# Gated forgetting and sliding-window attention, output projection, residual and layer norm

A Trainium2 kernel in raw Bass, and a series of changes to it. Each change is traced through the code, then its result is given.

The kernel projects 592 tokens into v, g, q and k tiles for sixteen head pairs, eight of forgetting attention and eight of sliding-window attention, and runs the attention of one pair beside the projections of the next. Every fp32 operand of the projections is split into a rounded part and a remainder (xh and xl, wh and wl), the scalar engine making the first and the vector engine the second. The gated results go to mixT, are split into mix_parts over the bytes of xh and xl, and are multiplied by the output weights in four column tiles, after which the vector engine adds the residual and normalises the rows. The GpSimd, scalar, vector and tensor engines walk the same list of stretches through `whole`, and counting semaphores such as projected, evacuated, mix_low, out_summed and residual order the engines. The sample tile packs 64 high and 64 low columns into one stationary operand, and join_sample with add_residual sums the two halves of its PSUM rows.

## The inputs

The reference program's inputs, by name, type and shape:

~~~text
x_prompt: float32 [1, 512, 2048]
x_sample: float32 [1, 64, 2048]
cache_fox_k: float32 [1, 1, 128, 16, 64]
cache_fox_v: float32 [1, 1, 128, 16, 64]
cache_fox_logf: float32 [1, 1, 128, 16]
cache_swa_k: float32 [1, 1, 128, 4, 64]
cache_swa_v: float32 [1, 1, 128, 4, 64]
meta_tokens: float32 [16, 2048]
w_in: float32 [1, 2048, 6672]
b_forget: float32 [1, 16]
swa_sinks: float32 [1, 16]
rel_bias: float32 [32, 16]
w_out: float32 [1, 2048, 2048]
ln_g: float32 [1, 2048]
ln_b: float32 [1, 2048]
~~~

## The kernel

This version passes the check below. Parts that the changes do not touch are left out, as marked.

~~~python
from contextlib import ExitStack
import numpy as np
import concourse.bass as bass
from concourse import mybir
F32 = mybir.dt.float32
F32R = mybir.dt.float32r
ALU = mybir.AluOpType
ACT = mybir.ActivationFunctionType
AX = mybir.AxisListType.X
P = 128
D_MODEL = 2048
SEQ, DEC_SEQ, PAST, N_META = 512, 64, 128, 16
HD, CHUNK = 64, 64
N_HEADS = 16
WINDOW = 128
N_BUCKETS, MAX_DISTANCE = 32, 128
SCALE = HD ** -0.5
ALPHA = 2.0 ** 0.25
LN_EPS = 1e-5
NEG = -1e30
KO = D_MODEL // P
TOK = N_META + SEQ + DEC_SEQ
NQ = SEQ + DEC_SEQ
NEW = N_META + SEQ
C_LEN = NEW + PAST + DEC_SEQ
C_SAMPLE = NEW
FOX_PAIRS = SWA_PAIRS = N_HEADS // 2
PAIRS = FOX_PAIRS + SWA_PAIRS
KV_SETS = FOX_PAIRS + 2
PROJ_TILES = 4 * FOX_PAIRS + 2 * 2 + 2 * SWA_PAIRS
NT = D_MODEL // 512
OUT_TILES = 4 * NT
W_TILES = PROJ_TILES + OUT_TILES
W_LEN = KO * P
X_PARTS = 8
MT = 5
REL = 384
STEPS = 8
GATES_AT = (2 * STEPS + 1, 2 * STEPS + 4, 2 * STEPS + 6, 3 * STEPS + 4)
GROUPS = 4
OUT_STEPS = KO * MT // GROUPS
TILE_STEPS = OUT_STEPS // 4
UNITS = [(index, head) for index in range(5) for head in range(2)]
QTILE = [3, 2, 1, 0, 4]
V_NEW, V_CACHE = 5, 6
# ... lines 46 to 54 left out
def bias_runs():
    buckets = [t5_bucket(i - 255) for i in range(REL)]
    cuts = [0] + [i for i in range(1, REL) if buckets[i] != buckets[i - 1]] + [REL]
    return [(a, b, buckets[a]) for a, b in zip(cuts, cuts[1:])]
class Fox:
    PIECES = 12
    @staticmethod
    def base(g):
        return 12 * g
    @staticmethod
    def first(u):
        return 2 * u if u < 2 else u + 2
    @staticmethod
    def keys(tile):
        return N_META + P * (tile + 1) if tile < 4 else PAST + DEC_SEQ
    @staticmethod
    def score_pieces(tile):
        return [(0, 272), (272, 528)] if tile == 3 else [(0, Fox.keys(tile))]
# ... lines 73 to 78 left out
class Swa:
    PIECES = 10
    @staticmethod
    def base(g):
        return 10 * g + 2 * FOX_PAIRS
    @staticmethod
    def first(u):
        return u
    @staticmethod
    def keys(tile):
        return {0: N_META + P, 4: PAST + DEC_SEQ}.get(tile, 2 * P)
    @staticmethod
    def score_pieces(tile):
        return [(0, Swa.keys(tile))]
# ... lines 93 to 99 left out
class Stretch:
    def __init__(self, tiles, n0, own=None, pair=None, kv=None, kind=None, g=None, kvs=None,
# ... lines 102 to 104 left out
        self.turn_before, self.keep, self.first, self.final = turn_before, keep, first, final
        self.steps = OUT_STEPS if final else STEPS * len(tiles)
        self.depth = 1 if final else 2
        if final:
            score, turn, value = [[u + c for u in range(10)] for c in (1, 3, 5)]
        elif self.steps >= 32:
            score, turn, value = [[2 * u + c for u in range(10)] for c in (1, 4, 7)]
        else:
            score, turn, value = [[min(u + c, self.steps - 1) for u in range(10)] for c in (1, 4, 7)]
        self.score_at, self.turn_at, self.value_at = score, turn, value
        self.out_at = None if kind is None or keep else value[-1] + 2
        self.before_at = 0 if final else 2
        self.v_at = None
# ... lines 118 to 120 left out
        self.end = max(self.steps, (self.out_at or 0) + 1)
    def at(self, plan, s):
        return [u for u in range(10) if self.kind and plan[u] == s]
    def bank(self, k, h):
        return 2 + h if self.first and k == 1 else h
    def score_bank(self, p):
        return 5 if self.final else 2 + p % 2
    def turn_bank(self, p):
        return 6 if self.final else 4 + p % 2
    def value_bank(self, u):
        return 7 if self.final else 6 + u % 2
    def heads_bank(self, part):
        return (6 if self.final else 4) + part
def build(nc, xT, w_all, w_ff, b_f, lf_cache, k_cache, v_cache, sinks, rel, keep_k, keep_v,
          x_p, x_s, ln_g, ln_b, y_p, y_s, fkT, fvT, lf_out, skT, svT, kept_k, kept_v):
    ctx = ExitStack()
    with ctx:
        place = [(nc.sbuf_base + 63) // 64 * 64]
        def sb(name, shape, dt, at=None):
            size = int(np.prod(shape[1:])) * 4
            if at is None:
                at = place[0]
                place[0] += (size + 31) // 32 * 32
            return nc.alloc_sbuf_tensor_at(name, shape, dt, offset=at)
        def sem(name):
            return ctx.enter_context(nc.semaphore(name))
        xh_at = place[0]
        xh = sb("xh", [P, KO, TOK], F32R)
        xl = sb("xl", [P, KO, TOK], F32R)
        mix_parts = sb("mix_parts", [P, KO, 2 * NQ], F32R, at=xh_at)
        LOW = SEQ + 2 * DEC_SEQ
        w_raw_at = place[0]
        w_raw = [sb(f"w_raw{i}", [P, W_LEN], F32) for i in range(2)]
        wh = [sb(f"wh{i}", [P, W_LEN], F32R) for i in range(2)]
        wl = [sb(f"wl{i}", [P, W_LEN], F32R) for i in range(2)]
        stage_at = place[0]
        x_raw = sb("x_raw", [P, KO, TOK], F32)
# ... lines 158 to 181 left out
        neg_max, total, recip = small[:, 0:5], small[:, 8:13], small[:, 16:21]
        sink_exp, sink_pair, neg_sink = small[:, 24:29], small[:, 32:34], small[:, 34:36]
        wff_parts = sb("wff_parts", [P, KO, 3, N_HEADS], F32R, at=cbc_at + TOK * 4)
        wff = o_nat[:, 0:2, :].rearrange("p a (b c) -> p (a b) c", c=N_HEADS)
        bias_rows, relT, lfc = pt[0:16, 0, 0:3, :], pt[0:16, 1, 0, 0:32], pt[0:16, 1, 1, :]
        bias_rows = bias_rows.rearrange("p a b -> p (a b)")
        z, e, u1, wk, az = (tb[0:16, i, :] for i in range(5))
        ones = cbc[0:16, 0, 0:TOK]
        lfT = kT[0:16, :]
        more_at, norm_at = attention_at, attention_at + 4 * 4 * W_LEN
        wh += [sb(f"wh{2 + i}", [P, W_LEN], F32R, at=more_at + 2 * i * 4 * W_LEN) for i in range(2)]
        wl += [sb(f"wl{2 + i}", [P, W_LEN], F32R, at=more_at + (2 * i + 1) * 4 * W_LEN) for i in range(2)]
        stats = sb("stats", [P, MT, NT, 6], F32, at=norm_at)
        moments = sb("moments", [P, MT, 2], F32, at=norm_at + 512)
        rstd = sb("rstd", [P, 2, MT], F32, at=norm_at + 576)
        eps = sb("eps", [P, 1], F32, at=norm_at + 640)
        sample_high = sb("sample_high", [P, 512], F32, at=norm_at + 704)
        gain = sb("gain", [P, D_MODEL], F32, at=w_raw_at)
        shift = sb("shift", [P, D_MODEL], F32, at=w_raw_at + 4 * W_LEN)
        ps = ctx.enter_context(nc.psum_tensor("ps", [P, 8, 512], F32))
        T_BANK, O_BANK = 4, 6
        c_rows = nc.dram_tensor("c_rows", [N_HEADS, C_LEN], F32, kind="Internal").ap()
        rel_rows = nc.dram_tensor("rel_rows", [N_HEADS, REL], F32, kind="Internal").ap()
        rel_copies = nc.dram_tensor("rel_copies", [N_HEADS, P, REL], F32, kind="Internal").ap()
        x_loaded = [sem(f"x_loaded{i}") for i in range(X_PARTS)]
        wff_loaded, small_loaded = sem("wff_loaded"), sem("small_loaded")
        wff_high, wff_low = sem("wff_high"), sem("wff_low")
        w_half_loaded = [sem(f"w_half_loaded{i}") for i in range(4)]
        w_loaded = [sem("w_loaded0"), sem("w_loaded1")]
        x_high, x_low = sem("x_high"), sem("x_low")
        w_high, w_low = sem("w_high"), sem("w_low")
        projected = [sem("projected0"), sem("projected1")]
        evacuated = [sem("evacuated0"), sem("evacuated1")]
        gates_joined = sem("gates_joined")
        gates_summed, gate_step, gate_exp = sem("gates_summed"), sem("gate_step"), sem("gate_exp")
        c_ready, c_stored, cq_turned, cq_ready = (sem(n) for n in ("c_ready", "c_stored", "cq_turned", "cq_ready"))
        lf_stored = sem("lf_stored")
        bias_made, bias_stored, bias_copied = sem("bias_made"), sem("bias_stored"), sem("bias_copied")
        constants, ones_made = sem("constants"), sem("ones_made")
        row_terms_loaded = sem("row_terms_loaded")
        k_cached, v_cached = sem("k_cached"), sem("v_cached")
        k_stored, v_stored, kept_stored = sem("k_stored"), sem("v_stored"), sem("kept_stored")
        pair_terms = sem("pair_terms")
        silu_tanh = sem("silu_tanh")
        scored, score_read, masked, max_ready = sem("scored"), sem("score_read"), sem("masked"), sem("max_ready")
        max_raw, exp_done, sink_done, total_done, recip_done = (
            sem(n) for n in ("max_raw", "exp_done", "sink_done", "total_done", "recip_done"))
        turned, turned_read = sem("turned"), sem("turned_read")
# ... lines 230 to 232 left out
        mix_high, mix_low = sem("mix_high"), sem("mix_low")
        rows_loaded, norm_loaded = sem("rows_loaded"), sem("norm_loaded")
        out_tile_done = sem("out_tile_done")
        out_summed, residual, stat_done = sem("out_summed"), sem("residual"), sem("stat_done")
        moments_ready, root_ready, rstd_ready, eps_ready, centred, normed = (
            sem(n) for n in ("moments_ready", "root_ready", "rstd_ready", "eps_ready", "centred", "normed"))
        sample_joined, sample_added = sem("sample_joined"), sem("sample_added")
        y_stored = sem("y_stored")
        pool_passed, pe_passed = sem("pool_passed"), sem("pe_passed")
        def whole(engine, run):
            run(Stretch("vgqk", 0, own=Fox, pair=0, kv=0, first=True))
            with engine.Fori(1, FOX_PAIRS) as g:
                run(Stretch("vgqk", 4 * g, own=Fox, pair=g, kv=g, kind=Fox, g=g - 1, kvs=g))
            for m in range(2):
                first, n0 = FOX_PAIRS + 4 * m, 4 * FOX_PAIRS + 10 * m
                run(Stretch("vgqk", n0, own=Swa, pair=first, kv=FOX_PAIRS + m, kind=Swa if m else Fox,
                            g=first - 1, kvs=FOX_PAIRS + m, turn_before=first - 2 if m else None, keep=True))
                with engine.Fori(first + 1, first + 4) as g:
                    run(Stretch("gq", 2 * g + (n0 + 2 - 2 * first), own=Swa, pair=g, kind=Swa, g=g - 1,
                                kvs=FOX_PAIRS + m + 1, turn_before=g - 2, keep=True))
            run(Stretch("", PROJ_TILES, kind=Swa, g=PAIRS - 1, kvs=KV_SETS, turn_before=PAIRS - 2, final=True))
        def span(kind_of_tile, h):
            if kind_of_tile in "kv":
                return h * (TOK // 2), TOK // 2
            return N_META + h * (NQ // 2), NQ // 2
        opening = [("x", 0), ("w", 0), ("w", 1), ("x", 1), ("x", 2), ("x", 3), ("w", 2), ("w", 3)]
        opening += [("x", i) for i in range(4, X_PARTS)]
        def x_part(i):
            return slice(i * KO // X_PARTS, (i + 1) * KO // X_PARTS)
        def w_part(i):
            return i % 2, slice(i // 2 * (W_LEN // 2), (i // 2 + 1) * (W_LEN // 2))
        def out_split(weights, s):
            t, r = divmod(s, TILE_STEPS)
            if r in (1, 3):
                weights(PROJ_TILES + t + 1, (t + 1) % 2, r // 2, out_free(0, t + 1) if t else None)
        def out_free(nt, q, back=2):
            before, a = divmod(q - back, 4)
            return (out_summed, MT * (nt + before + 1)) if a == 3 else (out_tile_done, 3 * (nt + before) + a + 1)
        def mixed_at(s):
            last = PAIRS - 1
            return [k for k in range(1, PAIRS) if s == (k - 1 if k < last else 16)]
        def last_bank(m):
            return (MT + m) % 8
        def row_range(m):
            return slice(0, P) if m < 4 else slice(P - DEC_SEQ, P)
        block = ctx.enter_context(nc.Block())
        @block.sync
        def _(sp):
            sp.dma_start(wff, w_ff).then_inc(wff_loaded, 16)
            for what, i in opening:
                if what == "x":
                    sp.dma_start(x_raw[:, x_part(i), :], xT[:, x_part(i), :]).then_inc(x_loaded[i], 16)
                else:
                    slot, a = w_part(i)
                    sp.dma_start(w_raw[slot][:, a], w_all[slot, :, a]).then_inc(w_half_loaded[i], 16)
                if what == "x" and i == 1:
                    for dst, src in ((bf[:], b_f), (lfc, lf_cache), (relT, rel),
                                     (sink[:], sinks.partition_broadcast(P))):
                        sp.dma_start(dst, src).then_inc(small_loaded, 16)
            def load_weights(n, slot, halves):
                sp.wait_ge(w_high, halves)
                sp.wait_ge(w_low, halves)
                sp.dma_start(w_raw[slot][:], w_all[bass.ds(n, 1)].rearrange("a p n -> p (a n)")
                             ).then_inc(w_loaded[slot], 16)
            load_weights(2, 0, 3)
            with sp.Fori(1, W_TILES // 2 - 1) as j:
# ... lines 299 to 301 left out
            for i, (dst, src) in enumerate(((gain, ln_g), (shift, ln_b))):
                sp.wait_ge(w_high, 2 * (W_TILES - 1 + i))
                sp.wait_ge(w_low, 2 * (W_TILES - 1 + i))
                sp.dma_start(dst[:], src.partition_broadcast(P)).then_inc(norm_loaded, 16)
            for m in range(MT):
                for half in range(2):
                    c = slice(half * (D_MODEL // 2), (half + 1) * (D_MODEL // 2))
                    sp.wait_ge(normed, 2 * m + half + 1)
                    out = y_p[m * P:(m + 1) * P, c] if m < 4 else y_s[:, c]
                    sp.dma_start(out, rows[row_range(m), m, c]).then_inc(y_stored, 16)
            sp.wait_ge(y_stored, 2 * 16 * MT)
        @block.gpsimd
        def _(pool):
            pool.dma_start(kept_k, keep_k).then_inc(kept_stored, 16)
            pool.dma_start(kept_v, keep_v).then_inc(kept_stored, 16)
            nc.gpsimd.memset(ident[:], 0.0).then_inc(constants, 1)
            nc.gpsimd.memset(causal[:], 0.0).then_inc(constants, 1)
            pool.wait_ge(constants, 2)
            nc.gpsimd.memset(bias[0:CHUNK, :, 3 * CHUNK:], NEG).then_inc(constants, 1)
# ... lines 321 to 340 left out
            def run(st):
                g, kv = st.pair, st.kv
                before = st.kind is not None
                if st.own is Swa and st.kind is Fox:
                    pool.dma_start(rel_copies, rel_rows.rearrange("h (o n) -> h o n", o=1)
                                   .broadcast_to([N_HEADS, P, REL])).then_inc(bias_copied, 16)
                    pool.wait_ge(bias_copied, 16)
                if kv is not None:
                    for h in range(2):
                        pool.wait_ge(evacuated[h], st.n0 + 1)
                    row = (kv if st.own is Fox else kv - FOX_PAIRS) * P
                    out = fvT if st.own is Fox else svT
                    pool.sem_inc(pool_passed, 1)
                    pool.dma_start(out[bass.ds(row, P), :], vT[:]).then_inc(v_stored, 16)
                if st.own is Fox:
                    pool.wait_ge(c_stored, 16)
                    if before:
                        pool.wait_ge(score_read, Fox.base(g))
                    pool.sem_inc(pool_passed, 1)
                    for head in range(2):
                        pool.dma_start(cbc[:, head, :], c_rows[bass.ds(2 * g + head, 1), :]
                                       .rearrange("a n -> (a n)").partition_broadcast(P)
                                       ).then_inc(row_terms_loaded, 16)
                if st.own is Swa:
                    pool.wait_ge(score_read, Swa.base(g))
                    pool.sem_inc(pool_passed, 1)
                    load_bias(g)
                if kv is not None:
                    if before:
                        pool.wait_ge(scored, st.kind.base(st.g) + st.kind.PIECES)
                    pool.sem_inc(pool_passed, 1)
                    pool.dma_start(kc[:], k_cache[bass.ds(kv, 1)].rearrange("a p n -> p (a n)")
                                   ).then_inc(k_cached, 16)
                    if before:
                        pool.wait_ge(valued, 10 * st.g + 10)
                    pool.sem_inc(pool_passed, 1)
                    pool.dma_start(v_nat[:, V_CACHE, :], v_cache[bass.ds(kv, 1)].rearrange("a p n -> p (a n)")
                                   ).then_inc(v_cached, 16)
                    for h in range(2):
                        pool.wait_ge(evacuated[h], st.n0 + len(st.tiles))
                    out = fkT if st.own is Fox else skT
                    pool.sem_inc(pool_passed, 1)
                    pool.dma_start(out[bass.ds(row, P), :], kT[:]).then_inc(k_stored, 16)
            whole(pool, run)
            for m in range(MT):
                if m in (0, 4):
                    last = -(-min(m + 4, MT) * D_MODEL // TOK) if m == 0 else KO
                    pool.wait_ge(mix_high, last)
                    pool.wait_ge(mix_low, last)
                src = x_p[m * P:(m + 1) * P, :] if m < 4 else x_s
                pool.dma_start(rows[row_range(m), m, :], src).then_inc(rows_loaded, 16)
            for s, n in ((v_stored, KV_SETS), (k_stored, KV_SETS), (kept_stored, 2), (lf_stored, 1)):
                pool.wait_ge(s, 16 * n)
        @block.scalar
        def _(act):
            def weights_high(n, slot, half, free=None):
                raw = slot % 2
                if half == 0:
                    act.wait_ge(w_loaded[raw], 8 * (n - raw))
                    if free is not None:
                        act.wait_ge(*free)
                a = half * (W_LEN // 2)
                nc.scalar.activation(wh[slot][:, a:a + W_LEN // 2], w_raw[raw][:, a:a + W_LEN // 2],
                                     ACT.Copy).then_inc(w_high, 1)
            def evacuate(st, k, h):
                tile, n = st.tiles[k], st.n0 + k
                act.wait_ge(projected[h], n + 1)
                first, width = span(tile, h)
                src = ps[:, st.bank(k, h), 0:width]
                if tile == "g":
                    nc.scalar.activation(g_tmp[:, h, :], src, ACT.Tanh, scale=0.5).then_inc(silu_tanh, 1)
                elif tile == "q":
                    nc.scalar.activation(qT[:, first - N_META:first - N_META + width], src, ACT.Copy,
                                         scale=SCALE).then_inc(evacuated[h], 1)
                else:
                    dst, stored = (kT, k_stored) if tile == "k" else (vT, v_stored)
                    if h == 0 and st.kind is not None:
                        act.wait_ge(stored, 16 * st.kv)
                    if h == 0 and st.first and tile == "k":
                        act.wait_ge(lf_stored, 16)
                    nc.scalar.activation(dst[:, first:first + width], src, ACT.Copy).then_inc(evacuated[h], 1)
            def probabilities(st, u):
                index, head = UNITS[u]
                tile, slot, n = QTILE[index], u % 5, 10 * st.g + u + 1
                q = P if tile < 4 else DEC_SEQ
                act.wait_ge(max_ready, n)
                t = tb[0:q, slot, 0:st.kind.keys(tile)]
                nc.scalar.activation(t, t, ACT.Exp, bias=neg_max[0:q, slot:slot + 1],
# ... lines 429 to 453 left out
            def normalize(st, u):
                index, head = UNITS[u]
                slot, n = u % 5, 10 * st.g + u + 1
                q = P if QTILE[index] < 4 else DEC_SEQ
                act.wait_ge(valued, n)
                act.wait_ge(recip_done, n)
                nc.scalar.activation(o_nat[0:q, index, HD * head:HD * head + HD], ps[0:q, st.value_bank(u), 0:HD],
                                     ACT.Copy, scale=recip[0:q, slot:slot + 1]).then_inc(value_read, 1)
            def opening_splits(st):
                act.wait_ge(wff_loaded, 16)
                nc.scalar.activation(wff_parts[:, :, 0, :], wff, ACT.Copy).then_inc(wff_high, 1)
                nc.scalar.activation(wff_parts[:, :, 1, :], wff, ACT.Copy).then_inc(wff_high, 1)
                for what, i in opening:
                    if what == "x":
                        act.wait_ge(x_loaded[i], 16)
                        nc.scalar.activation(xh[:, x_part(i), :], x_raw[:, x_part(i), :], ACT.Copy
                                             ).then_inc(x_high, 1)
                    else:
                        slot, a = w_part(i)
                        act.wait_ge(w_half_loaded[i], 16)
                        nc.scalar.activation(wh[slot][:, a], w_raw[slot][:, a], ACT.Copy).then_inc(w_high, 1)
                weights_high(2, 0, 0, (projected[1], 1))
                evacuate(st, 0, 0)
                evacuate(st, 0, 1)
                weights_high(2, 0, 1)
                evacuate(st, 1, 0)
            def gates(s):
                if s == GATES_AT[0]:
                    act.wait_ge(gates_summed, 1)
                    for h in range(2):
                        half = slice(h * (TOK // 2), (h + 1) * (TOK // 2))
                        ins = nc.scalar.activation(e[:, half], ps[32:48, O_BANK + h, 0:TOK // 2], ACT.Copy)
                    ins.then_inc(gates_joined, 1)
                    act.wait_ge(gate_step, 2)
                    nc.scalar.activation(e, az, ACT.Exp, scale=-1.0).then_inc(gate_exp, 1)
                elif s == GATES_AT[1]:
                    act.wait_ge(gate_step, 3)
                    nc.scalar.activation(az, u1, ACT.Ln).then_inc(gate_exp, 1)
            def mixed_high(ko):
                act.wait_ge(gated, 2 * ko + 2)
                nc.scalar.activation(mix_parts[:, ko, 0:NQ], mixT[:, ko, 0:NQ], ACT.Copy).then_inc(mix_high, 1)
            def run(st):
                if st.final:
                    mixed_high(0)
                if st.first:
                    opening_splits(st)
                for s in range(st.begin, st.end + 1):
                    k, r = divmod(s, STEPS)
                    if r == 4 and k < len(st.tiles):
                        evacuate(st, k, 0)
                    if r == 0 and 1 <= k <= len(st.tiles):
                        evacuate(st, k - 1, 1)
                    if k < len(st.tiles) and r in (1, 4):
                        n = st.n0 + k
                        weights_high(n + 1, (k + 1) % 2, r // 4,
                                     (projected[1], n))
                    if st.first and s in GATES_AT:
                        gates(s)
                    for u in st.at(st.score_at, s - 1):
                        probabilities(st, u)
                    for u in st.at(st.turn_at, s - 1):
                        keep_turned(st, u)
                    for u in st.at(st.value_at, s - 1):
                        normalize(st, u)
                    if st.final:
                        out_split(weights_high, s)
                        for ko in mixed_at(s):
                            mixed_high(ko)
            whole(act, run)
            def join_sample(nt, bank):
                act.wait_ge(out_summed, MT * (nt + 1))
                nc.scalar.activation(sample_high[P - DEC_SEQ:, :], ps[0:DEC_SEQ, bank, :], ACT.Copy
                                     ).then_inc(sample_joined, 1)
            act.wait_ge(k_stored, 16 * KV_SETS)
            act.wait_ge(v_stored, 16 * KV_SETS)
            with act.Fori(1, NT - 1) as nt:
                join_sample(nt - 1, MT - 1)
                for q in range(1, 5):
                    for half in range(2):
                        weights_high(PROJ_TILES + 4 * nt + q, q % 4, half, out_free(nt, q))
            for q in range(1, 4):
                for half in range(2):
                    weights_high(W_TILES - 4 + q, q, half, out_free(NT - 1, q, back=4))
            join_sample(NT - 2, MT - 1)
            act.wait_ge(eps_ready, 1)
            for m in range(MT):
                r = row_range(m)
                if m == MT - 1:
                    act.wait_ge(residual, MT * (NT - 1))
                    join_sample(NT - 1, last_bank(m))
                act.wait_ge(moments_ready, m + 1)
                nc.scalar.activation(rstd[r, 0, m:m + 1], moments[r, m, 1:2], ACT.Sqrt,
                                     bias=eps[r, :]).then_inc(root_ready, 1)
        @block.vector
        def _(dve):
            def weights_low(n, slot, half, free=None):
                dve.wait_ge(w_high, 2 * n + half + 1)
                a = slice(half * (W_LEN // 2), (half + 1) * (W_LEN // 2))
                nc.vector.tensor_tensor(wl[slot][:, a], w_raw[slot % 2][:, a], wh[slot][:, a].bitcast(F32),
                                        ALU.subtract).then_inc(w_low, 1)
            def silu(st, k, h):
                dve.wait_ge(silu_tanh, 2 * st.pair + h + 1)
                nc.vector.scalar_tensor_tensor(out=at_pair(st.pair, h * (NQ // 2), NQ // 2), in0=g_tmp[:, h, :],
                                               scalar=1.0, in1=ps[:, st.bank(k, h), 0:NQ // 2], op0=ALU.add,
                                               op1=ALU.mult).then_inc(evacuated[h], 1)
            def at_pair(g, first, width):
                return mixT[:, bass.ds(g, 1), first:first + width].rearrange("p a n -> p (a n)")
            def pair_constants(st):
# ... lines 562 to 565 left out
                else:
                    src = sink[:, bass.ds(2 * st.g - 2 * FOX_PAIRS, 2)]
                    nc.vector.tensor_copy(sink_pair, src).then_inc(pair_terms, 1)
                    nc.vector.tensor_scalar(neg_sink, src, -1.0, None, ALU.mult).then_inc(pair_terms, 1)
                dve.wait_ge(pair_terms, 2 * st.g + 2)
            def scores(st, u):
# ... lines 572 to 655 left out
            def gates(s):
                if s == GATES_AT[0]:
# ... lines 658 to 672 left out
                    dve.wait_ge(gate_step, 4)
                    nc.vector.reciprocal(wk, wk).then_inc(gate_step, 1)
                elif s == GATES_AT[1]:
                    dve.wait_ge(gate_step, 5)
                    nc.vector.tensor_tensor(wk, wk, e, ALU.mult).then_inc(gate_step, 1)
                    dve.wait_ge(gate_step, 6)
                    dve.wait_ge(gate_exp, 2)
                    nc.vector.tensor_tensor(wk, wk, az, ALU.mult).then_inc(gate_step, 1)
                    dve.wait_ge(gate_step, 7)
                    nc.vector.scalar_tensor_tensor(out=lfT, in0=z, scalar=0.0, in1=wk, op0=ALU.min,
                                                   op1=ALU.subtract).then_inc(gate_step, 1)
                    dve.wait_ge(gate_step, 8)
                    dve.wait_ge(ones_made, 1)
                    for i, (out, src, start) in enumerate((
# ... lines 687 to 691 left out
                        nc.vector.tensor_tensor_scan(out, ones[:, 0:n], src, start, ALU.mult,
                                                     ALU.add).then_inc(c_ready, 1)
                elif s == GATES_AT[2]:
                    bias_table()
                else:
                    dve.wait_ge(cq_turned, 1)
                    nc.vector.tensor_copy(cq[:, 0:4, :], ps[:, O_BANK, 0:64].rearrange("p (a b) -> p a b", b=16)
                                          ).then_inc(cq_ready, 1)
                    nc.vector.tensor_copy(cq[0:DEC_SEQ, 4, :], ps[0:DEC_SEQ, O_BANK, 64:80]).then_inc(cq_ready, 1)
                    dve.wait_ge(cq_ready, 2)
            def mixed_low(ko):
                dve.wait_ge(mix_high, ko + 1)
                for to, first, last in ((LOW, 0, SEQ), (NQ, SEQ, NQ)):
                    ins = nc.vector.tensor_tensor(mix_parts[:, ko, to:to + last - first], mixT[:, ko, first:last],
                                                  mix_parts[:, ko, first:last].bitcast(F32), ALU.subtract)
                ins.then_inc(mix_low, 1)
            def run(st):
                if st.final:
                    mixed_low(0)
                if st.kind:
                    pair_constants(st)
                if st.first:
                    opening_splits(st)
                for s in range(st.begin, st.end + 1):
                    k, r = divmod(s, STEPS)
                    if r == 4 and k < len(st.tiles) and st.tiles[k] == "g":
                        silu(st, k, 0)
                    if r == 0 and 1 <= k <= len(st.tiles) and st.tiles[k - 1] == "g":
                        silu(st, k - 1, 1)
                    if k < len(st.tiles) and r in (1, 4):
                        weights_low(st.n0 + k + 1, (k + 1) % 2, r // 4)
                    if st.first and s in GATES_AT:
                        gates(s)
                    for u in st.at(st.score_at, s):
                        scores(st, u)
                    for u in st.at(st.score_at, s - 2):
                        reciprocals(st, u)
                    if st.turn_before is not None and s == st.before_at:
                        gate_heads(st, st.turn_before)
                    if s == st.out_at:
                        gate_heads(st, st.g)
                    if s == st.v_at:
                        keep_values(st)
                    if st.final:
                        out_split(weights_low, s)
                        for ko in mixed_at(s):
                            mixed_low(ko)
            whole(dve, run)
            nc.vector.memset(eps[:], LN_EPS).then_inc(eps_ready, 1)
            def at_column_tile(m, nt):
                return rows[row_range(m), m, bass.ds(nt * 512, 512)]
            def add_residual(nt, m, bank):
                dve.wait_ge(out_summed, MT * nt + m + 1)
                row = at_column_tile(m, nt)
                if m == MT - 1:
                    dve.wait_ge(sample_joined, nt + 1)
                    high = sample_high[P - DEC_SEQ:, :]
                    nc.vector.tensor_tensor(high, high, ps[row_range(m), bank, :], ALU.add).then_inc(sample_added, 1)
                    dve.wait_ge(sample_added, nt + 1)
                    nc.vector.scalar_tensor_tensor(out=row, in0=row, scalar=ALPHA, in1=high, op0=ALU.mult,
                                                   op1=ALU.add).then_inc(residual, 1)
                    return
                nc.vector.scalar_tensor_tensor(out=row, in0=row, scalar=ALPHA, in1=ps[row_range(m), bank, :],
                                               op0=ALU.mult, op1=ALU.add).then_inc(residual, 1)
            def row_stats(nt, m):
                dve.wait_ge(residual, MT * nt + m + 1)
                out = stats[row_range(m), m, bass.ds(nt, 1), :].rearrange("p a b -> p (a b)")
                nc.vector.bn_stats(out, at_column_tile(m, nt)).then_inc(stat_done, 1)
            def split_low(t, slot):
                for half in range(2):
                    weights_low(PROJ_TILES + t, slot, half)
# ... lines 763 to 777 left out
            for m in range(MT):
                r = row_range(m)
                add_residual(NT - 1, m, last_bank(m))
                row_stats(NT - 1, m)
                dve.wait_ge(stat_done, MT * (NT - 1) + m + 1)
                nc.vector.bn_aggr(moments[r, m, :], stats[r, m, :, :].rearrange("p a b -> p (a b)")
                                  ).then_inc(moments_ready, 1)
# ... lines 785 to 788 left out
                for c in halves:
                    nc.vector.scalar_tensor_tensor(out=rows[r, m, c], in0=rows[r, m, c], scalar=moments[r, m, 0:1],
                                                   in1=gain[r, c], op0=ALU.subtract,
                                                   op1=ALU.mult).then_inc(centred, 1)
                dve.wait_ge(rstd_ready, m + 1)
                for i, c in enumerate(halves):
                    dve.wait_ge(centred, 2 * m + i + 1)
                    nc.vector.scalar_tensor_tensor(out=rows[r, m, c], in0=rows[r, m, c], scalar=rstd[r, 1, m:m + 1],
                                                   in1=shift[r, c], op0=ALU.mult, op1=ALU.add).then_inc(normed, 1)
        @block.tensor
        def _(pe):
            def project(st, k, h, quarter):
                n = st.n0 + k
                if quarter == 0:
                    pe.wait_ge(evacuated[h], 1 if st.first and k == 2 else n)
                if h == 0 and quarter % 2 == 0:
                    pe.wait_ge(w_low, 2 * n + quarter // 2 + 1)
                products(st, k, h, range(4 * quarter, 4 * quarter + 4))
            def products(st, k, h, chunks):
                first, width = span(st.tiles[k], h)
                for ko in chunks:
                    w = slice(ko * P, (ko + 1) * P)
                    for i, (a, b) in enumerate(((wh, xh), (wh, xl), (wl, xh))):
                        ins = nc.tensor.matmul(ps[:, st.bank(k, h), 0:width], a[k % 2][:, w],
                                               b[:, ko, first:first + width],
                                               start=(ko == 0 and i == 0), stop=(ko == KO - 1 and i == 2))
                    if ko == KO - 1:
                        ins.then_inc(projected[h], 1)
            def opening_products(st):
                pe.wait_ge(wff_low, 1)
                for i in range(X_PARTS):
                    pe.wait_ge(x_low, i + 1)
                    if i == X_PARTS - 1:
                        pe.wait_ge(constants, 6)
                    chunks = range(x_part(i).start, x_part(i).stop)
                    for ko in chunks:
                        w = wff_parts[:, ko, :, :].rearrange("p a b -> p (a b)")
                        for h in range(2):
                            half = slice(h * (TOK // 2), (h + 1) * (TOK // 2))
                            for x in (xh, xl):
                                ins = nc.tensor.matmul(ps[0:48, O_BANK + h, 0:TOK // 2], w, x[:, ko, half],
                                                       start=(ko == 0 and x is xh), stop=(ko == KO - 1 and x is xl))
                    if i == X_PARTS - 1:
                        ins.then_inc(gates_summed, 1)
                    for k in range(2):
                        if i % 4 == 0:
                            pe.wait_ge(w_low, 2 * (i // 4) + k + 1)
                        if k == 0 or i < X_PARTS - 2:
                            for h in range(2):
                                products(st, k, h, chunks)
                for h in range(2):
                    products(st, 1, h, range(x_part(X_PARTS - 2).start, KO))
            def turn_gates():
                pe.wait_ge(c_ready, 3)
                for index in range(5):
                    tile = QTILE[index]
                    first, q = (N_META + P * tile, P) if tile < 4 else (NEW + PAST, DEC_SEQ)
                    ins = nc.tensor.transpose(ps[0:q, O_BANK, 16 * index:16 * index + 16], cT[:, first:first + q],
                                              ident[0:16, 0:16])
                ins.then_inc(cq_turned, 1)
            def score(st, u):
                index, head = UNITS[u]
                tile, r = QTILE[index], slice(HD * head, HD * head + HD)
# ... lines 852 to 927 left out
                                               ((N_META + 3 * P, P), (NEW, DEC_SEQ)))):
                    for j, (first, w) in enumerate(blocks):
                        ins = nc.tensor.transpose(ps[0:w, T_BANK + bank, j * P:(j + 1) * P],
                                                  vT[:, first:first + w], ident[:])
                    ins.then_inc(v_turned, 1)
            def out_group(tile, slot, ko, m, bank):
                k4 = ko % 4
                w = slice(k4 * 512, (k4 + 1) * 512)
                if m == MT - 1:
                    both = mix_parts[:, ko, SEQ:LOW]
                    products = [(both, wh), (both, wl)]
                else:
                    high, low = (mix_parts[:, ko, a:a + P] for a in (m * P, LOW + m * P))
                    products = [(high, wh), (high, wl), (low, wh)]
                for i, (a, b) in enumerate(products):
                    ins = nc.tensor.matmul(ps[:, bank, :], a, b[slot][:, w], start=(ko == 0 and i == 0),
                                           stop=(ko == KO - 1 and i == len(products) - 1))
                return ins
            def out_chunk_waits(t, ko):
                if ko % 2 == 0:
                    pe.wait_ge(w_low, 2 * PROJ_TILES + 2 * t + ko % 4 // 2 + 1)
                pe.wait_ge(mix_low, ko + 1)
            def out_step(s):
                for i in range(GROUPS * s, GROUPS * (s + 1)):
# ... lines 952 to 955 left out
                    if ko == 0:
                        if m < 2:
                            pe.wait_ge(evacuated[m], PROJ_TILES)
                        else:
                            pe.wait_ge(score_read if m < 4 else turned_read, Swa.base(PAIRS - 1))
                    ins = out_group(t, t % 2, ko, m, m)
                    if ko == KO - 1:
                        ins.then_inc(out_summed, 1)
                    elif ko % 4 == 3 and m == MT - 1:
                        ins.then_inc(out_tile_done, 1)
            def run(st):
                if st.first:
                    opening_products(st)
                for s in range(st.begin, st.end):
                    k, r = divmod(s, STEPS)
                    for u in st.at(st.value_at, s):
                        values(st, u)
                    for u in st.at(st.turn_at, s):
                        turn(st, u)
                    for u in st.at(st.score_at, s):
                        score(st, u)
                    if st.turn_before is not None and s == st.before_at:
                        turn_heads(st, st.turn_before)
                    if s == st.out_at:
                        turn_heads(st, st.g)
                    if s == st.v_at:
                        turn_values(st)
                    if k < len(st.tiles):
                        project(st, k, r // 4, r % 4)
                    if st.first and s == GATES_AT[3]:
                        turn_gates()
                    if st.final:
                        out_step(s)
# ... lines 989 to 1014 left out
def kernel(x_prompt, x_sample, cache_fox_k, cache_fox_v, cache_fox_logf, cache_swa_k, cache_swa_v,
# ... lines 1016 to 1023 left out
    def columns(first, heads):
        return np.concatenate([np.arange(first + HD * h, first + HD * h + HD) for h in heads])
# ... lines 1026 to 1045 left out
    def cached_keys(c):
        return c.transpose(1, 2, 0).reshape(-1, P, PAST)
    def cached_values(c):
        return c.reshape(PAST, -1, P).transpose(1, 0, 2)
# ... lines 1050 to 1073 left out
    for name, a in arrays.items():
        ins[f"in_{name}"] = np.ascontiguousarray(a)
        args[name] = nc.dram_tensor(f"in_{name}", a.shape, F32, kind="ExternalInput").ap()
    for name, shape in outputs.items():
        args[name] = nc.dram_tensor(f"out_{name}", shape, F32, kind="ExternalOutput").ap()
# ... lines 1079 to 1081 left out
    def split(a, heads):
        a = a.T.reshape(1, 1, TOK, heads, HD)
        return a[:, :, :NEW], a[:, :, NEW:]
# ... lines 1085 to 1096 left out
~~~

## The check

Each version is built for the chip and then run in the instruction-level simulator with its race detector on. The run must end, and the outputs must be finite and agree with the reference within bounds. A version can fail by a data race (a PSUM bank conflict among them), a semaphore race, a deadlock, NaN or inf, wrong values, a read of memory that it has not written, or a refusal by the build. The simulator fills memory that was never written with NaN and refuses most reads of bytes that still belong to an earlier tile.

## Change 1, to the kernel above

~~~diff
--- before.py
+++ after.py
@@ -144,11 +144,8 @@
             return nc.alloc_sbuf_tensor_at(name, shape, dt, offset=at)
         def sem(name):
             return ctx.enter_context(nc.semaphore(name))
-        xh_at = place[0]
         xh = sb("xh", [P, KO, TOK], F32R)
         xl = sb("xl", [P, KO, TOK], F32R)
-        mix_parts = sb("mix_parts", [P, KO, 2 * NQ], F32R, at=xh_at)
-        LOW = SEQ + 2 * DEC_SEQ
         w_raw_at = place[0]
         w_raw = [sb(f"w_raw{i}", [P, W_LEN], F32) for i in range(2)]
         wh = [sb(f"wh{i}", [P, W_LEN], F32R) for i in range(2)]
@@ -195,7 +192,6 @@
         moments = sb("moments", [P, MT, 2], F32, at=norm_at + 512)
         rstd = sb("rstd", [P, 2, MT], F32, at=norm_at + 576)
         eps = sb("eps", [P, 1], F32, at=norm_at + 640)
-        sample_high = sb("sample_high", [P, 512], F32, at=norm_at + 704)
         gain = sb("gain", [P, D_MODEL], F32, at=w_raw_at)
         shift = sb("shift", [P, D_MODEL], F32, at=w_raw_at + 4 * W_LEN)
         ps = ctx.enter_context(nc.psum_tensor("ps", [P, 8, 512], F32))
@@ -236,7 +232,6 @@
         out_summed, residual, stat_done = sem("out_summed"), sem("residual"), sem("stat_done")
         moments_ready, root_ready, rstd_ready, eps_ready, centred, normed = (
             sem(n) for n in ("moments_ready", "root_ready", "rstd_ready", "eps_ready", "centred", "normed"))
-        sample_joined, sample_added = sem("sample_joined"), sem("sample_added")
         y_stored = sem("y_stored")
         pool_passed, pe_passed = sem("pool_passed"), sem("pe_passed")
         def whole(engine, run):
@@ -491,7 +486,7 @@
                     nc.scalar.activation(az, u1, ACT.Ln).then_inc(gate_exp, 1)
             def mixed_high(ko):
                 act.wait_ge(gated, 2 * ko + 2)
-                nc.scalar.activation(mix_parts[:, ko, 0:NQ], mixT[:, ko, 0:NQ], ACT.Copy).then_inc(mix_high, 1)
+                nc.scalar.activation(xh[:, ko, 0:NQ], mixT[:, ko, 0:NQ], ACT.Copy).then_inc(mix_high, 1)
             def run(st):
                 if st.final:
                     mixed_high(0)
@@ -520,27 +515,18 @@
                         for ko in mixed_at(s):
                             mixed_high(ko)
             whole(act, run)
-            def join_sample(nt, bank):
-                act.wait_ge(out_summed, MT * (nt + 1))
-                nc.scalar.activation(sample_high[P - DEC_SEQ:, :], ps[0:DEC_SEQ, bank, :], ACT.Copy
-                                     ).then_inc(sample_joined, 1)
             act.wait_ge(k_stored, 16 * KV_SETS)
             act.wait_ge(v_stored, 16 * KV_SETS)
             with act.Fori(1, NT - 1) as nt:
-                join_sample(nt - 1, MT - 1)
                 for q in range(1, 5):
                     for half in range(2):
                         weights_high(PROJ_TILES + 4 * nt + q, q % 4, half, out_free(nt, q))
             for q in range(1, 4):
                 for half in range(2):
                     weights_high(W_TILES - 4 + q, q, half, out_free(NT - 1, q, back=4))
-            join_sample(NT - 2, MT - 1)
             act.wait_ge(eps_ready, 1)
             for m in range(MT):
                 r = row_range(m)
-                if m == MT - 1:
-                    act.wait_ge(residual, MT * (NT - 1))
-                    join_sample(NT - 1, last_bank(m))
                 act.wait_ge(moments_ready, m + 1)
                 nc.scalar.activation(rstd[r, 0, m:m + 1], moments[r, m, 1:2], ACT.Sqrt,
                                      bias=eps[r, :]).then_inc(root_ready, 1)
@@ -701,10 +687,8 @@
                     dve.wait_ge(cq_ready, 2)
             def mixed_low(ko):
                 dve.wait_ge(mix_high, ko + 1)
-                for to, first, last in ((LOW, 0, SEQ), (NQ, SEQ, NQ)):
-                    ins = nc.vector.tensor_tensor(mix_parts[:, ko, to:to + last - first], mixT[:, ko, first:last],
-                                                  mix_parts[:, ko, first:last].bitcast(F32), ALU.subtract)
-                ins.then_inc(mix_low, 1)
+                nc.vector.tensor_tensor(xl[:, ko, 0:NQ], mixT[:, ko, 0:NQ], xh[:, ko, 0:NQ].bitcast(F32),
+                                        ALU.subtract).then_inc(mix_low, 1)
             def run(st):
                 if st.final:
                     mixed_low(0)
@@ -743,14 +727,6 @@
             def add_residual(nt, m, bank):
                 dve.wait_ge(out_summed, MT * nt + m + 1)
                 row = at_column_tile(m, nt)
-                if m == MT - 1:
-                    dve.wait_ge(sample_joined, nt + 1)
-                    high = sample_high[P - DEC_SEQ:, :]
-                    nc.vector.tensor_tensor(high, high, ps[row_range(m), bank, :], ALU.add).then_inc(sample_added, 1)
-                    dve.wait_ge(sample_added, nt + 1)
-                    nc.vector.scalar_tensor_tensor(out=row, in0=row, scalar=ALPHA, in1=high, op0=ALU.mult,
-                                                   op1=ALU.add).then_inc(residual, 1)
-                    return
                 nc.vector.scalar_tensor_tensor(out=row, in0=row, scalar=ALPHA, in1=ps[row_range(m), bank, :],
                                                op0=ALU.mult, op1=ALU.add).then_inc(residual, 1)
             def row_stats(nt, m):
@@ -840,6 +816,7 @@
                     products(st, 1, h, range(x_part(X_PARTS - 2).start, KO))
             def turn_gates():
                 pe.wait_ge(c_ready, 3)
+                pe.wait_ge(constants, 6)
                 for index in range(5):
                     tile = QTILE[index]
                     first, q = (N_META + P * tile, P) if tile < 4 else (NEW + PAST, DEC_SEQ)
@@ -931,17 +908,12 @@
                                                   vT[:, first:first + w], ident[:])
                     ins.then_inc(v_turned, 1)
             def out_group(tile, slot, ko, m, bank):
+                q0 = m * P if m < 4 else NQ - P
                 k4 = ko % 4
                 w = slice(k4 * 512, (k4 + 1) * 512)
-                if m == MT - 1:
-                    both = mix_parts[:, ko, SEQ:LOW]
-                    products = [(both, wh), (both, wl)]
-                else:
-                    high, low = (mix_parts[:, ko, a:a + P] for a in (m * P, LOW + m * P))
-                    products = [(high, wh), (high, wl), (low, wh)]
-                for i, (a, b) in enumerate(products):
-                    ins = nc.tensor.matmul(ps[:, bank, :], a, b[slot][:, w], start=(ko == 0 and i == 0),
-                                           stop=(ko == KO - 1 and i == len(products) - 1))
+                for i, (a, b) in enumerate(((xh, wh), (xh, wl), (xl, wh))):
+                    ins = nc.tensor.matmul(ps[:, bank, :], a[:, ko, q0:q0 + P], b[slot][:, w],
+                                           start=(ko == 0 and i == 0), stop=(ko == KO - 1 and i == 2))
                 return ins
             def out_chunk_waits(t, ko):
                 if ko % 2 == 0:
~~~

The change drops mix_parts and sample_high, keeps the split mix in xh and xl, and runs the sample tile as three products over the last P query columns. Two things are to be checked: whether every projection read of xh and xl ends before mixed_high and mixed_low write there, and whether the window at q0 puts the sample queries on the PSUM rows that row_range gives add_residual.

Each projection tile increments `projected[h]` on its last matmul, under `if ko == KO - 1:`. `PROJ_TILES` is 52, and tile 51 is a q tile, so the scalar engine's `evacuate` waits at `act.wait_ge(projected[h], n + 1)` for 52 on half 1 before the final stretch, where `mixed_high(0)` is its first write of mixed data. Matmuls complete in program order, as the Trainium skill states under "TensorE: Matmul & The Clock Gate", so no projection read of xh or xl is outstanding. `mixed_low` follows `dve.wait_ge(mix_high, ko + 1)`, and the output products follow `pe.wait_ge(mix_low, ko + 1)`, with one increment per chunk.

For m = 4, q0 is 576 - 128 = 448, and the columns 448 to 575 are the stationary operand, so PSUM row j is query 448 + j. Sample queries 512 to 575 land on rows 64 to 127, which is `slice(P - DEC_SEQ, P)`. Those rows already hold all three products, so the plain `add_residual` line is complete. Rows 0 to 63 repeat prompt queries and are not read for m = 4. The shown waits on sample_joined are gone together with its increments.

Verdict: it passes the check.

Result: the version passed the check.

## Change 2, on top of change 1

~~~diff
--- before.py
+++ after.py
@@ -192,6 +192,7 @@
         moments = sb("moments", [P, MT, 2], F32, at=norm_at + 512)
         rstd = sb("rstd", [P, 2, MT], F32, at=norm_at + 576)
         eps = sb("eps", [P, 1], F32, at=norm_at + 640)
+        sample_high = sb("sample_high", [P, 512], F32, at=norm_at + 704)
         gain = sb("gain", [P, D_MODEL], F32, at=w_raw_at)
         shift = sb("shift", [P, D_MODEL], F32, at=w_raw_at + 4 * W_LEN)
         ps = ctx.enter_context(nc.psum_tensor("ps", [P, 8, 512], F32))
@@ -791,11 +792,10 @@
                     if ko == KO - 1:
                         ins.then_inc(projected[h], 1)
             def opening_products(st):
+                pe.wait_ge(constants, 6)
                 pe.wait_ge(wff_low, 1)
                 for i in range(X_PARTS):
                     pe.wait_ge(x_low, i + 1)
-                    if i == X_PARTS - 1:
-                        pe.wait_ge(constants, 6)
                     chunks = range(x_part(i).start, x_part(i).stop)
                     for ko in chunks:
                         w = wff_parts[:, ko, :, :].rearrange("p a b -> p (a b)")
@@ -816,7 +816,6 @@
                     products(st, 1, h, range(x_part(X_PARTS - 2).start, KO))
             def turn_gates():
                 pe.wait_ge(c_ready, 3)
-                pe.wait_ge(constants, 6)
                 for index in range(5):
                     tile = QTILE[index]
                     first, q = (N_META + P * tile, P) if tile < 4 else (NEW + PAST, DEC_SEQ)
~~~

The change moves the tensor engine's wait for constants from the last x part and turn_gates to the start of opening_products, and declares sample_high without using it. Two things are to be checked: whether constants reaches 6 depends on nothing the tensor engine does after that wait, and whether every tensor-engine read of ident, turn_gates included, comes after it in program order.

The printed body of `opening_products`, with the `products` that it calls, increments two semaphores: `projected[h]` under `if ko == KO - 1:`, and `gates_summed` under `if i == X_PARTS - 1:`. Chunk 15 belongs to x part 7, so neither is raised before the last part. In the version it starts from, the wait for 6 stood at the head of that part, before the tensor engine's first increment. The new place is earlier by parts 0 to 6, which hold matmuls and waits and no increment. The count of 6 was reached there without anything signalled by the tensor engine, and the move takes no signal away, so no circle can form.

The first call in `whole` has `first=True`, and `run` calls `opening_products(st)` before its step loop. The printed reads of ident are transposes: `turn_gates` at step 28 with `ident[0:16, 0:16]`, and the transposes of vT with `ident[:]`. The matmuls of the opening do not name it. All transposes therefore stand behind the wait in the engine's one program, and the awaited count is still 6. sample_high is given `at=`, so `place[0]` does not move, and no instruction touches it.

Verdict: it passes the check.

Result: the version passed the check.

## Change 3, on top of change 2

~~~diff
--- before.py
+++ after.py
@@ -192,7 +192,6 @@
         moments = sb("moments", [P, MT, 2], F32, at=norm_at + 512)
         rstd = sb("rstd", [P, 2, MT], F32, at=norm_at + 576)
         eps = sb("eps", [P, 1], F32, at=norm_at + 640)
-        sample_high = sb("sample_high", [P, 512], F32, at=norm_at + 704)
         gain = sb("gain", [P, D_MODEL], F32, at=w_raw_at)
         shift = sb("shift", [P, D_MODEL], F32, at=w_raw_at + 4 * W_LEN)
         ps = ctx.enter_context(nc.psum_tensor("ps", [P, 8, 512], F32))
@@ -203,7 +202,6 @@
         x_loaded = [sem(f"x_loaded{i}") for i in range(X_PARTS)]
         wff_loaded, small_loaded = sem("wff_loaded"), sem("small_loaded")
         wff_high, wff_low = sem("wff_high"), sem("wff_low")
-        w_half_loaded = [sem(f"w_half_loaded{i}") for i in range(4)]
         w_loaded = [sem("w_loaded0"), sem("w_loaded1")]
         x_high, x_low = sem("x_high"), sem("x_low")
         w_high, w_low = sem("w_high"), sem("w_low")
@@ -280,7 +278,7 @@
                     sp.dma_start(x_raw[:, x_part(i), :], xT[:, x_part(i), :]).then_inc(x_loaded[i], 16)
                 else:
                     slot, a = w_part(i)
-                    sp.dma_start(w_raw[slot][:, a], w_all[slot, :, a]).then_inc(w_half_loaded[i], 16)
+                    sp.dma_start(w_raw[slot][:, a], w_all[slot, :, a]).then_inc(w_loaded[slot], 16)
                 if what == "x" and i == 1:
                     for dst, src in ((bf[:], b_f), (lfc, lf_cache), (relT, rel),
                                      (sink[:], sinks.partition_broadcast(P))):
@@ -392,7 +390,7 @@
             def weights_high(n, slot, half, free=None):
                 raw = slot % 2
                 if half == 0:
-                    act.wait_ge(w_loaded[raw], 8 * (n - raw))
+                    act.wait_ge(w_loaded[raw], 8 * (n - raw) + 32)
                     if free is not None:
                         act.wait_ge(*free)
                 a = half * (W_LEN // 2)
@@ -466,7 +464,7 @@
                                              ).then_inc(x_high, 1)
                     else:
                         slot, a = w_part(i)
-                        act.wait_ge(w_half_loaded[i], 16)
+                        act.wait_ge(w_loaded[slot], 16 * (i // 2) + 16)
                         nc.scalar.activation(wh[slot][:, a], w_raw[slot][:, a], ACT.Copy).then_inc(w_high, 1)
                 weights_high(2, 0, 0, (projected[1], 1))
                 evacuate(st, 0, 0)
@@ -792,7 +790,6 @@
                     if ko == KO - 1:
                         ins.then_inc(projected[h], 1)
             def opening_products(st):
-                pe.wait_ge(constants, 6)
                 pe.wait_ge(wff_low, 1)
                 for i in range(X_PARTS):
                     pe.wait_ge(x_low, i + 1)
@@ -816,6 +813,7 @@
                     products(st, 1, h, range(x_part(X_PARTS - 2).start, KO))
             def turn_gates():
                 pe.wait_ge(c_ready, 3)
+                pe.wait_ge(constants, 6)
                 for index in range(5):
                     tile = QTILE[index]
                     first, q = (N_META + P * tile, P) if tile < 4 else (NEW + PAST, DEC_SEQ)
~~~

The change counts the opening weight halves on w_loaded instead of w_half_loaded, raises the later thresholds by 32, removes sample_high, and moves the constants wait to turn_gates. Two things are to be checked: whether w_loaded[slot] at 16 proves that the first half has landed while the second may be in flight, and whether no tensor-engine read of ident precedes the wait in turn_gates.

`w_part(0)` is slot 0, half 0, and `w_part(2)` is slot 0, half 1. The sync engine issues both loads in its `opening` loop, with only other loads between them and no wait, and both now add 16 to `w_loaded[0]`. For i = 0 the scalar engine waits for `16 * (i // 2) + 16`, which is 16, and then reads `w_raw[0][:, 0:1024]`.

The Trainium skill, "DMA: Bandwidth & Descriptors", says that a load of 128 partitions adds 1 from each of 16 engines as each one finishes, and that two loads in flight on one semaphore can fill each other's count. Eight engines that have finished both halves give 16 while the other eight have not landed the first. The wait can pass on either load's increments, on the chip too. Slot 1 has the same fault with i = 1 and 3. The threshold for n = 2, 48, is right: 32 plus 16.

The wait in `turn_gates` covers only transposes from step 28 on. Any read of ident there or before follows `opening_products`, which needs `w_low`, so the weight wait is met first.

Verdict: it fails with a semaphore race.

Result: the version failed with a semaphore race.

~~~text
SemaphoreRace: Activation (I-397) waits for semaphore $112 w_loaded0 >= 16, which can be met by SP (I-95) (incremented it to 16) and also by SP (I-104) (incremented it to 32): on hardware the wait may pass after either.
~~~
